# A change to a kernel

A Trainium2 kernel in Tile. Each change is traced through the code before it is run; then its result is given, and at the end why.

## The inputs

From the reference program:

~~~python
D_MODEL = 2048
BATCH = 1
SEQ = 256
DEPTH = 1
RMS_EPS = 1e-6
GLA_HEADS = 4
GLA_DK = D_MODEL // 2 // GLA_HEADS
GLA_DV = D_MODEL // GLA_HEADS
GLA_QK = GLA_HEADS * GLA_DK
GLA_V = GLA_HEADS * GLA_DV
GLA_GATE_RANK = 16
GLA_TAU = 16.0
GLA_CHUNK = 64
DSA_HEADS = 16
DSA_HEAD_DIM = 128
DSA_W = DSA_HEADS * DSA_HEAD_DIM
IDX_HEADS = 8
IDX_DIM = 64
IDX_TOPK_MAX = 256
DSA_QBLOCK = 64
ROPE_THETA = 500000.0
ROPE_FRACTION = 4
D_FF = -(-8 * D_MODEL // (3 * 256)) * 256
N_MOD = 6
IN_SPLITS = (GLA_QK, GLA_QK, GLA_V, GLA_V, GLA_GATE_RANK,
             DSA_W, DSA_W, DSA_W,
             IDX_HEADS * IDX_DIM, IDX_DIM, IDX_HEADS,
             D_MODEL, D_MODEL)
IN_WIDTH = sum(IN_SPLITS)
kernel_name = "hybrid_gla_dsa_gated_merge_adaln"
_drawn_inputs = setup_inputs
def setup_inputs(seed: int = 0) -> dict:
    key = jax.random.key(seed)
    ks = jax.random.split(key, 17)
    f32 = jnp.float32
    def dense(k, shape, fan_in):
        return jax.random.normal(k, shape, f32) * (fan_in ** -0.5)
    x = jax.random.normal(ks[0], (BATCH, SEQ, D_MODEL), f32)
    c = jax.random.normal(ks[1], (BATCH, D_MODEL), f32)
    positions = jnp.broadcast_to(jnp.arange(SEQ, dtype=jnp.int32)[None, :], (BATCH, SEQ))
    norm1_gain = 1.0 + 0.02 * jax.random.normal(ks[2], (DEPTH, D_MODEL), f32)
    norm2_gain = 1.0 + 0.02 * jax.random.normal(ks[3], (DEPTH, D_MODEL), f32)
    w_ada = dense(ks[4], (DEPTH, D_MODEL, N_MOD * D_MODEL), D_MODEL)
    b_ada = 0.02 * jax.random.normal(ks[5], (DEPTH, N_MOD * D_MODEL), f32)
    w_in = dense(ks[6], (DEPTH, D_MODEL, IN_WIDTH), D_MODEL)
    gla_gate_up = dense(ks[7], (DEPTH, GLA_GATE_RANK, GLA_QK), GLA_GATE_RANK)
    gla_gate_bias = 0.1 * jax.random.normal(ks[8], (DEPTH, GLA_QK), f32)
    gla_norm_gain = 1.0 + 0.02 * jax.random.normal(ks[9], (DEPTH, GLA_V), f32)
    w_branch_gla = dense(ks[10], (DEPTH, GLA_V, D_MODEL), GLA_V)
    w_branch_dsa = dense(ks[11], (DEPTH, DSA_W, D_MODEL), DSA_W)
    w_merge_out = dense(ks[12], (DEPTH, D_MODEL, D_MODEL), D_MODEL)
    w_ffn_gate_up = dense(ks[13], (DEPTH, D_MODEL, 2 * D_FF), D_MODEL)
    w_ffn_down = dense(ks[14], (DEPTH, D_FF, D_MODEL), D_FF)
    final_norm_gain = 1.0 + 0.02 * jax.random.normal(ks[15], (D_MODEL,), f32)
    return {"x": x, "c": c, "positions": positions,
            "norm1_gain": norm1_gain, "norm2_gain": norm2_gain,
            "w_ada": w_ada, "b_ada": b_ada, "w_in": w_in,
            "gla_gate_up": gla_gate_up, "gla_gate_bias": gla_gate_bias,
            "gla_norm_gain": gla_norm_gain, "w_branch_gla": w_branch_gla,
            "w_branch_dsa": w_branch_dsa, "w_merge_out": w_merge_out,
            "w_ffn_gate_up": w_ffn_gate_up, "w_ffn_down": w_ffn_down,
            "final_norm_gain": final_norm_gain}
def setup_inputs(seed=0):
    import zlib
    import numpy as np
    out = dict(_drawn_inputs(seed))
    spreads = {}
    factors = {'norm2_gain': 4.21, 'gla_gate_bias': 3.529, 'gla_norm_gain': 8.0, 'final_norm_gain': 2.745}
    for name, (base, spread) in spreads.items():
        noise = np.random.default_rng([zlib.crc32(name.encode()), seed]).standard_normal(out[name].shape)
        drawn = base * np.exp(spread * noise) if base else spread * noise
        out[name] = __import__('jax').numpy.asarray(drawn.astype(out[name].dtype))
    for name, factor in factors.items():
        out[name] = (out[name] * factor).astype(out[name].dtype)
    return out
~~~

## The kernel

This version passes the check below. Parts that the changes do not touch are left out, as marked.

~~~python
from collections import deque
from contextlib import ExitStack
import concourse.bass as bass
import concourse.tile as tile
from concourse import mybir
F32 = mybir.dt.float32
F32R = mybir.dt.float32r
I32 = mybir.dt.int32
AF = mybir.ActivationFunctionType
ALU = mybir.AluOpType
AX = mybir.AxisListType
PSUM = bass.MemoryType.PSUM
D = 2048
S = 256
KT = D // 128
DFF = 5632
EPS = 1e-6
C_Q, C_V, C_R, C_LR = 0, 2048, 4096, 6144
C_DQ, C_DK, C_DV, C_IDX, C_GA, C_GB = 6160, 8208, 10256, 12304, 12888, 14936
SMALL = (16, 8, 4, 2, 1)
RAW_BUFS = 3
EARLY_RAWS = 3
HL_BUFS = 4
AHEAD = 2
INIT_KTS = (4, 4, 4, 4)
ADA_DONE = 8
ADA_LEAD = (0, 2, 4)
MID = 2
NORM_STEPS = "p 01 11 p p 20 21 30 31"
NORM_DONE = "0000 1233 3333 4557 7777 7777"
SLOT = 3.6
ORDER = "d0 a0 a1 d1 a2 a3 d2 y0 y1 d3 y2 y3"
FF_PARTS = ((0, 4), (4, 4), (8, 3))
NEG = -1.0e30
FILL = -3.0e38
TAKEN = -3.4e38
TWO_PI_PARTS = (6.0, 0.25, 0.03125, 0.001953125, -1.7817820413768004e-05)
PI = 3.141592653589793
class Mm:
    def __init__(self, w, k0, nk, c0, nc, grp, first, last):
        self.w, self.k0, self.nk, self.c0, self.nc = w, k0, nk, c0, nc
        self.grp, self.first, self.last = grp, first, last
        self.by_token = self.defer = False
        self.home = ()
        self.ahead = AHEAD
class Grp:
    def __init__(self, act, evac, need=None, late=False, cost=0.6):
        self.act, self.evac, self.need, self.late, self.cost, self.ps = act, evac, need, late, cost, None
        self.mid = None
class Lr:
    pass
class Ada:
    def __init__(self, c0, nc, nseg, j0, nj, acc, pre=None):
        self.c0, self.nc, self.nseg, self.j0, self.nj, self.acc, self.pre = c0, nc, nseg, j0, nj, acc, pre
        self.by_seg = False
class Call:
    def __init__(self, fn):
        self.fn = fn
class Thread:
    def __init__(self):
        self.q, self.cur = deque(), None
    def add(self, gen):
        self.q.append(gen)
    def step(self):
        while True:
            if self.cur is None:
                if not self.q:
                    return None
                self.cur = self.q.popleft()
            try:
                return next(self.cur) or 0.0
            except StopIteration:
                self.cur = None
    def drain(self, until=lambda: False):
        while not until():
            if self.step() is None:
                return
def tile_layer(tc, x, c, positions, norm1_gain, norm2_gain, w_ada, b_ada, w_in, gate_up, gate_bias,
               gla_gain, w_gla, w_dsa, w_merge, w_ffn_up, w_ffn_down, final_gain, cst, out):
    nc = tc.nc
    pe, act, dve, pool, sp = nc.tensor, nc.scalar, nc.vector, nc.gpsimd, nc.sync
    with (
        tc.tile_pool(name="const", bufs=1) as cp,
        tc.tile_pool(name="stream", bufs=1) as stp,
        tc.tile_pool(name="big", bufs=1) as bp,
        tc.tile_pool(name="psum", bufs=1, space=PSUM) as pp,
        ExitStack() as late_pools,
        tc.manual_schedule(),
    ):
        early = ExitStack()
        wp = early.enter_context(tc.tile_pool(name="early", bufs=1))
        serial = [0]
        def name(s):
            serial[0] += 1
            return f"{s}_{serial[0]}"
        def psum_main():
            return pp.tile([128, 512], F32, tag="pm", bufs=4, name=name("pm"))
        def psum_aux():
            return pp.tile([128, 512], F32, tag="pa", bufs=3, name=name("pa"))
        def psum_held():
            return pp.tile([128, 512], F32, tag="ph", bufs=1, name=name("ph"))
        def g8(tag, dt=F32, shape=(128, D)):
            return bp.tile(list(shape), dt, tag=tag, bufs=1 if tag in ("gC", "gD") else 2, name=name(tag))
        def parts8(tag):
            return g8(tag, F32R, (128, 8, S))
        def hpair():
            return bp.tile([128, KT, 2, S], F32R, tag="h", bufs=1, name=name("h"))
        def work(tag, bufs, shape, dt=F32):
            return wp.tile(list(shape), dt, tag=tag, bufs=bufs, name=name(tag))
        def t4(tag):
            return work(tag, 4 if tag == "mm" else 1, [128, 2, 512])
        def t2(tag):
            return work(tag, 2, [128, 384])
        cc = cp.tile([128, 528], F32, name="cc")
        act.dma_start(cc, cst)
        ident, mask, invf = cc[:, 0:128], cc[:, 128:512], cc[:, 512:528]
        maskv = mask.rearrange("p (l t i) -> p l t i", l=6, t=2)
        craw = cp.tile([128, 16], F32, name="craw")
        sp.dma_start(craw, c.rearrange("(p j) -> p j", j=16))
        xs = [g8("gB") for _ in range(2)]
        for t in range(2):
            sp.dma_start(xs[t], x[t * 128:(t + 1) * 128, :])
        rows = work("rows", 1, [128, 2, 128])
        rows0, rows1 = rows[:, 0], rows[:, 1]
        act.dma_start(rows0[0:96, :], b_ada.rearrange("(r q) -> r q", q=128))
        act.dma_start(rows0[96:112, :], norm1_gain.rearrange("(r q) -> r q", q=128))
        act.dma_start(rows1[0:16, :], norm2_gain.rearrange("(r q) -> r q", q=128))
        act.dma_start(rows1[16:32, :], gla_gain.rearrange("(r q) -> r q", q=128))
        act.dma_start(rows1[32:40, :], gate_bias.rearrange("(r q) -> r q", q=128))
        posi = cp.tile([128, 2], I32, name="posi")
        act.dma_start(posi, positions.rearrange("(t p) -> p t", p=128), allow_slow_non_contiguous=True)
        ones = cp.tile([128, 128], F32, name="ones")
        pool.memset(ones, 1.0)
        half = cp.tile([128, 2], F32, name="half")
        pool.memset(half, -0.5)
        sc = cp.tile([128, 16], F32, name="sc")
        act.activation(sc, craw, AF.Silu)
        cols = cp.tile([128, 152], F32, name="cols")
        pcol = psum_aux()
        pe.transpose(pcol[:, 0:112], rows0[0:112, :], ident[0:112, 0:112])
        pe.transpose(pcol[:, 112:152], rows1[0:40, :], ident[0:40, 0:40])
        dve.tensor_copy(cols, pcol[:, 0:152])
        b_sh1, b_sc1, b_sh2, b_sc2 = (cols[:, i * 16:i * 16 + 16] for i in (0, 1, 3, 4))
        n1c, n2c, gngc, gbc = cols[:, 96:112], cols[:, 112:128], cols[:, 128:144], cols[:, 144:152]
        mods = cp.tile([128, 4, KT], F32, name="mods")
        A1, B1, A2, B2 = (mods[:, i, :] for i in range(4))
        posf = cp.tile([128, 2], F32, name="posf")
        ang = cp.tile([128, 2, 16], F32, name="ang")
        kf = cp.tile([128, 2, 16], F32, name="kf")
        sin = cp.tile([128, 2, 16], F32, name="sin")
        cos = cp.tile([128, 2, 16], F32, name="cos")
        def rope_tables():
            pool.tensor_copy(posf, posi)
            for t in range(2):
                dve.tensor_scalar_mul(ang[:, t], invf, posf[:, t:t + 1])
            dve.tensor_scalar(kf, ang, 1.0 / (2 * PI), 12582912.0, ALU.mult, ALU.add)
            dve.tensor_scalar_sub(kf, kf, 12582912.0)
            for part in TWO_PI_PARTS:
                dve.scalar_tensor_tensor(ang, kf, -part, ang, ALU.mult, ALU.add)
            dve.tensor_scalar_add(cos, ang, PI / 2)
# ... lines 161 to 166 left out
        def rstd_of(ss, n, k):
            pool.tensor_scalar(ss, ss, 1.0 / n, EPS, ALU.mult, ALU.add)
            pool.tensor_tensor(ss, ss, half[:, 0:k], ALU.pow)
        def mean_of_three(ss):
            pool.tensor_tensor(ss[:, :, 0], ss[:, :, 0], ss[:, :, 1], ALU.add)
            pool.tensor_tensor(ss[:, :, 0], ss[:, :, 0], ss[:, :, 2], ALU.add)
            pool.tensor_scalar(ss[:, :, 0], ss[:, :, 0], 1.0 / D, EPS, ALU.mult, ALU.add)
        def last_rstd(dst, ss, t):
            pool.tensor_scalar(dst, ss[:, t, 3:4], 1.0 / D, ss[:, t, 0:1], ALU.mult, ALU.add)
            pool.tensor_tensor(dst, dst, half[:, 0:1], ALU.pow)
        qa, qb, qc, qn = Thread(), Thread(), Thread(), Thread()
        state = {}
        h1 = hpair()
        def act_h(h):
            return lambda kt: (h[:, kt, 0, :], h[:, kt, 1, :])
        def act_g8(hi, lo):
            return lambda kt: (hi[kt // 8][:, kt % 8, :], lo[kt // 8][:, kt % 8, :])
        items = []
        def add_group(w, c0, ncol, grp, k0=0, nkt=KT, extra=None):
            for k in range(k0, k0 + nkt, 4):
                nk = min(4, k0 + nkt - k)
                items.append(Mm(w, k, nk, c0, ncol, grp, k == k0, k + nk == k0 + nkt))
                if extra:
                    extra()
        def by_token(at):
            items[at].defer = items[at + 1].by_token = True
        def load(it):
            if it.extra:
                raw = work("raw", EARLY_RAWS, [128, D])
            else:
                raw = stp.tile([128, D], F32, tag="raw", bufs=RAW_BUFS, name=name("raw"))
# ... lines 198 to 211 left out
        def pre_ada(it):
            if it.pre:
                it.pre()
            a = it.acc()
            segs = [slice(i, i + 1) for i in range(it.nseg)] if it.by_seg else [slice(0, it.nseg)]
            for g in segs:
                for j in range(it.nj):
# ... lines 219 to 224 left out
        def pre_mm(it, rests_last=False):
            it.hl = []
            if isinstance(it, Lr):
                it.both = (stp.tile([128, 1024], F32R, tag="hi", bufs=HL_BUFS, name=name("hi"))[:, 0:KT * 32]
                           .rearrange("p (k v n) -> p k v n", k=KT, v=2))
                hv, lv, src = it.both[:, :, 0], it.both[:, :, 1], it.raw[:, :, 0:16]
                act.copy(hv, src)
                dve.tensor_sub(lv, src, hv.bitcast(F32))
                yield
                return
# ... lines 235 to 238 left out
            for k in range(0, nk, per):
                src = it.raw[:, k:k + min(per, nk - k)]
                m = src.shape[1]
                if home:
                    hv, lv = (h[:, k:k + m] for h in home)
                else:
                    hv, lv = (stp.tile([128, 1024], F32R, tag=v, bufs=HL_BUFS, name=name(v))[:, 0:m * ncol]
                              .rearrange("p (k n) -> p k n", k=m) for v in ("hi", "lo"))
                act.copy(hv, src)
                it.hl.append((hv, lv))
                rests.append(lambda lv=lv, src=src, hv=hv: dve.tensor_sub(lv, src, hv.bitcast(F32)))
                if not rests_last:
                    rests.pop()()
# ... lines 252 to 255 left out
        def pre(its):
            gens = [(pre_ada if isinstance(it, Ada) else pre_mm)(it) for it in its]
            while gens:
                for g in gens[:]:
                    if next(g, gens) is gens:
                        gens.remove(g)
        def main(it):
            if isinstance(it, Lr):
                ps = psum_main()
                for kt in range(KT):
                    pe.matmul(ps[0:32], it.both[:, kt].rearrange("p v n -> p (v n)"),
                              h1[:, kt].rearrange("p a t -> p (a t)"), start=kt == 0, stop=kt == KT - 1)
                it.evac(ps)
                return
            g = it.grp
            if it.first:
                g.ps = [psum_main() for _ in range(2)]
                g.deferred = []
            parts = [(hv[:, k], lv[:, k]) for hv, lv in it.hl for k in range(hv.shape[1])]
            def products(it, parts, k, t):
                kt = it.k0 + k
                if g.need:
                    g.need(kt, t)
                xh, xl = g.act(kt)
                hv, lv = parts[k]
                o = g.ps[t][:, 0:it.nc]
                a, b = xh[:, t * 128:(t + 1) * 128], xl[:, t * 128:(t + 1) * 128]
                pe.matmul(o, a, hv, start=it.first and k == 0, stop=False)
                pe.matmul(o, a, lv, start=False, stop=False)
                pe.matmul(o, b, hv, start=False, stop=it.last and k == it.nk - 1)
            for k in range(it.nk):
                for t in range(1 if it.defer or it.by_token else 2):
# ... lines 288 to 304 left out
            def loads():
                nonlocal ld
                while ld < len(raws):
                    kind = raws[ld].extra
                    held = sum(it.extra == kind for it in raws[pr:ld])
                    if held >= (EARLY_RAWS if kind else RAW_BUFS):
                        return
                    load(raws[ld])
                    ld += 1
# ... lines 314 to 330 left out
            def pre_steps(**order):
                nonlocal pr, pre_mms
                yield from pre_mm(raws[pr], **order)
                pr += 1
                pre_mms += 1
                loads()
# ... lines 337 to 367 left out
        def first_norm():
            ss = cp.tile([128, 2, 4], F32, name="ss1")
            for t in range(2):
                for n in range(4):
                    junk = psum_main()
                    act.activation(junk, xs[t][:, n * 512:(n + 1) * 512], AF.Square, accum_out=ss[:, t, n:n + 1])
            s1 = cp.tile([128, 2, 2], F32, name="s1")
            pool.tensor_tensor(s1, ss[:, :, 0:2], ss[:, :, 2:4], ALU.add)
            pool.tensor_tensor(s1[:, :, 0], s1[:, :, 0], s1[:, :, 1], ALU.add)
            rstd_of(s1[:, :, 0], D, 2)
            for t in range(2):
                act.mul(xs[t], xs[t], s1[:, t, 0:1])
        def mod_columns(ps, n, A, B, bsc, bsh, gain):
            dve.tensor_tensor(B, ps[:, 0:n], bsh, ALU.add)
            dve.tensor_tensor(A, ps[:, n:2 * n], bsc, ALU.add)
            dve.scalar_tensor_tensor(A, A, 1.0, gain, ALU.add, ALU.mult)
        def modulated(kts, h, A, B, temp, on_act, between=None):
            for kt in kts:
                src = xs[kt // 8][:, (kt % 8) * S:(kt % 8 + 1) * S]
                tmp = temp()
                act.activation(h[:, kt, 0, :], src, AF.Identity, bias=B[:, kt:kt + 1], scale=A[:, kt:kt + 1])
                if on_act:
                    act.activation(tmp, src, AF.Identity, bias=B[:, kt:kt + 1], scale=A[:, kt:kt + 1])
                else:
                    dve.tensor_scalar(tmp, src, A[:, kt:kt + 1], B[:, kt:kt + 1], ALU.mult, ALU.add)
                if between:
                    between(kt)
                dve.tensor_sub(h[:, kt, 1, :], tmp, h[:, kt, 0, :].bitcast(F32))
        adac = bp.tile([128, D], F32, tag="acc", bufs=1, name="acc")
        def column_sums(blocks, dst):
            for i in range(0, len(blocks), 4):
                ps = psum_aux()
                part = blocks[i:i + 4]
                for j, b in enumerate(part):
                    pe.transpose(ps[:, j * 128:(j + 1) * 128], b, ident)
                dve.reduce_sum(dst[:, i:i + len(part)], ps[:, 0:len(part) * 128].rearrange("p (j c) -> p j c", c=128), AX.X)
        def transpose_x():
            pts = {}
            for k in range(0, KT, 2):
                pts[k] = psum_main() if k % 4 else psum_aux()
                for i in range(2):
                    for t in range(2):
                        pe.transpose(pts[k][:, i * S + t * 128:i * S + t * 128 + 128],
                                     xs[t][:, (k + i) * 128:(k + i + 1) * 128], ident)
                for w in sorted(pts):
                    if min(2 * w + 4, KT) <= k + 2:
                        act.copy(xs[w // 8][:, (w % 8) * S:(w % 8 + 2) * S], pts.pop(w))
        def init_columns(s, k0, nk):
            a2 = init_acc(s, nk)
            pc = cp.tile([128, 2 * nk], F32, name=name("pc"))
            column_sums([a2[:, seg, a * 128:(a + 1) * 128] for seg in range(2) for a in range(nk)], pc)
            kk = slice(k0, k0 + nk)
            mod_columns(pc, nk, A1[:, kk], B1[:, kk], b_sc1[:, kk], b_sh1[:, kk], n1c[:, kk])
        def init_modulate(k0, nk, on_act=True, between=None):
            modulated(range(k0, k0 + nk), h1, A1, B1, lambda: work("mod", 2, [128, S]), on_act, between)
        def first_slice():
            split = state["pre_steps"](rests_last=True)
            next(split)
            init_columns(*slices[0])
            init_modulate(*slices[0][1:], False, lambda kt: kt % 2 == 0 and next(split, None))
            next(split, None)
# ... lines 429 to 431 left out
        def init_evac(s, g):
            dst = (qk, vv, rr)[g // 4]
            o = (g % 4) * 512
            def f(ps):
                for t in range(2):
                    d = dst[t][:, o:o + 512]
                    if s == 0:
                        act.copy(d, ps[t])
                    else:
                        dve.tensor_tensor(d, d, ps[t], ALU.add)
            return f
        def init_acc(s, nk):
            w = nk * 128
            a = adac[:, (s % 2) * 1024:(s % 2) * 1024 + 2 * w] if w <= 512 else adac[:, 0:2 * w]
            return a.rearrange("p (s n) -> p s n", s=2)
        def init_ada(s, k0, nk):
            w = nk * 128
            nj = max(1, D // (2 * w))
            nj = 16 // -(-16 // nj)
            a = init_acc(s, nk)
            return [Ada(k0 * 128, w, 2, j0, nj, lambda: a) for j0 in range(0, 16, nj)]
# ... lines 453 to 457 left out
        def first_transposes():
            first_norm()
            transpose_x()
# ... lines 461 to 464 left out
        at = {}
# ... lines 466 to 480 left out
        def init_end():
            nonlocal wp
            early.close()
            wp = late_pools.enter_context(tc.tile_pool(name="work", bufs=1))
            rope_tables()
            state["gup"] = t4("fC")[0:32].rearrange("p a b -> p (a b)")
            for i in range(2):
                act.dma_start(state["gup"][i * 16:(i + 1) * 16], gate_up)
            state["at"] = work("AT", 1, [128, 3, 128])
            state["dg"] = work("dg", 1, [128, 2, 32])
            pool.memset(state["at"], 0.0)
            pool.memset(state["dg"], 0.0)
        items.append(Call(init_end))
        def lr_evac(ps):
            lrT = t2("PT")
            act.copy(lrT[0:32, 0:S], ps[0:32, 0:S])
            dve.tensor_tensor(lrT[0:16, 0:S], lrT[0:16, 0:S], ps[0:16, S:2 * S], ALU.add)
            state["lrT"] = lrT
            state["lr"] = True
            qa.add(gla())
# ... lines 501 to 505 left out
        def gla():
# ... lines 507 to 573 left out
            def small(pg, l, lhs, rhs):
                for kb in range(8):
                    o = pg[(kb % 4) * 32:(kb % 4) * 32 + 32, (l * 2 + kb // 4) * 32:(l * 2 + kb // 4) * 32 + 32]
                    for d in range(2):
                        cs = slice(d * S + kb * 32, d * S + kb * 32 + 32)
                        pe.matmul(o, lhs[:, cs], rhs[:, cs], start=d == 0, stop=d == 1)
            prep(0, pairs[0])
            yield 1.6
            for h in range(4):
                pg = psum_held()
                q_, k_ = qT[:, h * 512:(h + 1) * 512], kT[:, h * 512:(h + 1) * 512]
                for i, pair in enumerate(pairs):
                    if i < 2:
                        pb = psum_aux()
                    for l, s in enumerate(pair):
# ... lines 589 to 597 left out
                        elif s == 32:
                            for bl in range(4):
                                for d in range(2):
                                    o = d * S + bl * 64
                                    p0 = (bl % 2) * 64
                                    c0 = (bl // 2) * 32
                                    pe.matmul(pb[p0:p0 + 32, c0:c0 + 32], w[:, o:o + 32], w[:, o + 32:o + 64], start=d == 0, stop=d == 1)
                        else:
                            small(pg, SMALL.index(s), w, w)
                    if i == 0:
                        act.copy(at[:, 1, :], pb[:, 0:128])
                        act.copy(at[0:64, 0::2, 64:128], pb[0:64, 128:256].rearrange("p (t i) -> p t i", t=2))
                    if i == 1:
                        for p0 in (0, 64):
                            act.copy(at[p0:p0 + 32, 0::2, p0 + 32:p0 + 64], pb[p0:p0 + 32, 0:64].rearrange("p (t i) -> p t i", t=2))
                    if i == 3:
                        small(pg, 5, k_, q_)
                        for l in range(6):
                            dve.copy_predicated(dg, maskv[:, l].bitcast(I32), pg[:, l * 64:(l + 1) * 64].rearrange("p (t i) -> p t i", t=2))
                        for b in range(4):
                            r = slice(b * 32, b * 32 + 32)
                            dve.tensor_copy(at[r, 0::2, r], dg[r])
                        yield 1.4
# ... lines 621 to 623 left out
                    else:
                        prep(h, pairs[i + 1])
                        yield 1.6
                ss = work("ss", 2, [128, 2])
                hs[h] = ss
                vs = [vv[t][:, h * 512:(h + 1) * 512] for t in range(2)]
                po = [psum_aux() for _ in range(2)]
                pe.matmul(po[0], at[:, 0, :], vs[0], start=True, stop=True)
                pe.matmul(po[1], at[:, 1, :], vs[0], start=True, stop=False)
                pe.matmul(po[1], at[:, 2, :], vs[1], start=False, stop=True)
                for t in range(2):
                    r = rr[t][:, h * 512:(h + 1) * 512]
# ... lines 636 to 645 left out
            for h in range(4):
                for i in range(2):
                    ps = psum_aux()
                    for a in range(2):
                        for t in range(2):
                            o = h * 512 + (i * 2 + a) * 128
                            pe.transpose(ps[:, a * S + t * 128:a * S + t * 128 + 128], rr[t][:, o:o + 128], ident)
                    for a in range(2):
                        kt = h * 4 + i * 2 + a
                        g = gngc[:, kt:kt + 1]
                        hi, lo = oa[kt // 8][:, kt % 8, :], oa[2 + kt // 8][:, kt % 8, :]
                        act.mul(hi, ps[:, a * S:(a + 1) * S], g)
                        dve.scalar_tensor_tensor(lo, ps[:, a * S:(a + 1) * S], g, hi.bitcast(F32), ALU.mult, ALU.subtract)
                yield 1.6
            state["gla"] = True
        def scale_o(h):
            for t in range(2):
                r = rr[t][:, h * 512:(h + 1) * 512]
                dve.tensor_scalar_mul(r, r, hs[h][:, t:t + 1])
        def rope(v, nh, dh, rot, step):
            hf = rot // 2
            vt = v.rearrange("p t (h e) -> p t h e", e=dh)
            a, b = vt[:, :, :, 0:hf], vt[:, :, :, hf:rot]
            co, si = (w[:, :, ::step].unsqueeze(2).to_broadcast([128, 2, nh, hf]) for w in (cos, sin))
            tmp = work("rp", 1, [128, 2, 128])
            u, w = (tmp[:, i, 0:2 * nh * hf].rearrange("p (t h e) -> p t h e", t=2, h=nh) for i in range(2))
            pool.tensor_tensor(u, a, si, ALU.mult)
            pool.tensor_tensor(w, b, si, ALU.mult)
            pool.tensor_tensor(a, a, co, ALU.mult)
            pool.tensor_tensor(a, a, w, ALU.subtract)
            pool.tensor_tensor(b, b, co, ALU.mult)
            pool.tensor_tensor(b, b, u, ALU.add)
        ikw = cp.tile([128, 2, 72], F32, name="ikw")
        bias = cp.tile([128, 384], F32, name="bias")
        BT = ((0, 128), (128, 384))
        def idx_evac(g):
            def f(ps):
                if g == 0:
                    state["iq"] = t4("tm")
                iq = state["iq"]
                for t in range(2):
                    if g == 0:
                        act.copy(iq[:, t, 0:292], ps[t][:, 0:292])
                    else:
                        act.copy(iq[:, t, 292:512], ps[t][:, 0:220])
                        dve.tensor_copy(ikw[:, t], ps[t][:, 220:292])
                if g == 1:
                    qb.add(idx_transposes())
            return f
        def idx_transposes():
# ... lines 696 to 701 left out
            for i in range(2):
                ps = psum_aux()
                for a in range(2):
                    for t in range(2):
                        pe.transpose(ps[:, a * S + t * 128:a * S + t * 128 + 128],
                                     iq[:, t, (i * 2 + a) * 128:(i * 2 + a + 1) * 128], ident)
                dve.tensor_copy(iqT[:, i * 512:(i + 1) * 512], ps)
            ik2 = t4("mm")
            for t in range(2):
                for a in range(2):
                    pool.tensor_copy(ik2[:, t, a * 64:(a + 1) * 64], ikw[:, t, 0:64])
            yield 1.3
            ps = psum_aux()
            for t in range(2):
                pe.transpose(ps[:, t * 128:(t + 1) * 128], ik2[:, t, 0:128], ident)
            ikT = t2("PT")
            dve.tensor_copy(ikT[:, 0:S], ps[:, 0:S])
# ... lines 719 to 721 left out
        def idx(iqT, ikT):
            for h in range(8):
                ps = psum_aux()
                p0 = (h % 2) * 64
                for t, (a, b) in enumerate(BT):
                    o = (h // 2) * S + t * 128
                    pe.matmul(ps[:, a:b], iqT[p0:p0 + 64, o:o + 128], ikT[p0:p0 + 64, 0:b - a], start=True, stop=True)
                rl = t2("S")
                act.activation(rl[:, 0:384], ps[:, 0:384], AF.Relu, scale=0.125)
                for t, (a, b) in enumerate(BT):
                    w = ikw[:, t, 64 + h:65 + h]
                    if h == 0:
                        dve.tensor_scalar_mul(bias[:, a:b], rl[:, a:b], w)
                    else:
                        dve.scalar_tensor_tensor(bias[:, a:b], rl[:, a:b], w, bias[:, a:b], ALU.mult, ALU.add)
                if h % 2:
                    yield 1.4
            wk = t2("S")
            pool.affine_select(wk[:, 0:128], bias[:, 0:128], [[-1, 128]], ALU.is_ge, FILL, base=0, channel_multiplier=1)
            pool.affine_select(wk[:, 128:384], bias[:, 128:384], [[-1, 256]], ALU.is_ge, FILL, base=128, channel_multiplier=1)
            yield 0.1
            top = work("top", 2, [128, 8])
            for r in range(8):
                for a, b in BT:
                    dve.max(top, wk[:, a:b])
                    dve.match_replace(wk[:, a:b], top, wk[:, a:b], TAKEN)
                if r % 2:
                    yield 2.6
            dve.tensor_scalar(bias, wk[:, 0:384], TAKEN, -1.0, ALU.is_equal, ALU.add)
            dve.tensor_scalar_mul(bias, bias, -NEG)
            pool.affine_select(bias[:, 0:128], bias[:, 0:128], [[-1, 128]], ALU.is_ge, NEG, base=0, channel_multiplier=1)
            pool.affine_select(bias[:, 128:384], bias[:, 128:384], [[-1, 256]], ALU.is_ge, NEG, base=128, channel_multiplier=1)
            state["bias"] = True
            yield 0.8
        for g in range(2):
            add_group(w_in, C_IDX + g * 292, 292, Grp(act_h(h1), idx_evac(g)))
        seg_items = []
        accs = {}
        def seg_start(i):
            def f():
                if i == 0:
                    qa.drain(lambda: "gla" in state)
                elif i < 3:
                    reduce_columns(i - 1)
                accs["t"] = bp.tile([128, D], F32, tag="acc", bufs=1, name=name("acc"))
            return f
        def reduce_columns(i):
            dst, b = ((A2, b_sc2), (B2, b_sh2))[i]
            column_sums([accs["t"][:, a * 128:(a + 1) * 128] for a in range(KT)], dst)
            dve.tensor_tensor(dst, dst, b, ALU.add)
            if i == 0:
                dve.scalar_tensor_tensor(A2, A2, 1.0, n2c, ALU.add, ALU.mult)
        def bcast_row(tag, row):
            t = g8(tag)
            act.dma_start(t, row.unsqueeze(0).to_broadcast([128, D]))
            return t
        def reduce_rows(dst, n):
            o = slice(n * 512, (n + 1) * 512)
            ps = psum_aux()
            pe.matmul(ps, ones, accs["t"][:, o], start=True, stop=True)
            dve.tensor_tensor(dst[:, o], dst[:, o], ps, ALU.add)
        for i, seg in enumerate((4, 3, 2, 5)):
            for j in range(16):
                seg_items.append(Ada(seg * D, D, 1, j, 1, lambda: accs["t"].unsqueeze(1), seg_start(i) if j == 0 else None))
        every = [0]
        def spread(limit):
            def f():
                every[0] += 2
                if every[0] >= 3 and len(seg_items) > limit:
                    every[0] -= 3
                    items.append(seg_items.pop(0))
            return f
        heads = {}
        done_heads = [0]
        ob = {}
        def qk_evac(which, g):
            def f(ps):
                qb.drain()
                tm = t4("tm")
                for t in range(2):
                    if which == 0:
                        act.mul(tm[:, t], ps[t], 128 ** -0.5)
                    else:
                        dve.tensor_copy(tm[:, t], ps[t])
                qb.add(qk_transposes(which, g, tm))
            return f
        def qk_transposes(which, g, tm):
            rope(tm, 4, 128, 32, 1)
            yield 0.2
            yield 0.2
            qc.drain(lambda: done_heads[0] >= g * 4)
            dst = t4("fB" if which else "fA").rearrange("p a b -> p (a b)")
            heads[g, which] = dst
            for i in range(2):
                ps = psum_aux()
                for a in range(2):
                    for t in range(2):
                        pe.transpose(ps[:, a * S + t * 128:a * S + t * 128 + 128],
                                     tm[:, t, (i * 2 + a) * 128:(i * 2 + a + 1) * 128], ident)
                (act.copy if i else dve.tensor_copy)(dst[:, i * 512:(i + 1) * 512], ps)
                yield 0.4
        def v_evac(g):
            def f(ps):
                qc.drain(lambda: done_heads[0] >= g * 4)
                qa.drain(lambda: "z" in state)
                v = t4("fC")
                for t in range(2):
                    (act.copy if t else dve.tensor_copy)(v[:, t], ps[t])
                heads[g, 2] = v
                qc.add(attend(g))
            return f
        def attend(g):
            if g > 0:
                qa.drain(lambda: "gla" in state)
            ob[g] = g8(("gD", "gC", "gr", "gr")[g], F32R, (128, 4, 2, S))
            qb.drain(lambda: (g, 1) in heads and (g, 0) in heads)
            q, k, v = (heads.pop((g, i)) for i in range(3))
            pt = st = None
            for h in range(6):
                nst = npt = None
                if h < 4:
                    ps = psum_aux()
                    for t, (a, b) in enumerate(BT):
                        o = h * S + t * 128
                        pe.matmul(ps[:, a:b], q[:, o:o + 128], k[:, h * S:h * S + b - a], start=True, stop=True)
                    nst = t2("S")
                    dve.tensor_tensor(nst[:, 0:384], ps[:, 0:384], bias, ALU.add)
                    mx = work("mx", 2, [128, 2])
                    sm = work("sm", 2, [128, 2])
                    for t, (a, b) in enumerate(BT):
                        dve.reduce_max(mx[:, t:t + 1], nst[:, a:b], AX.X, negate=True)
                    for t, (a, b) in enumerate(BT):
                        act.activation(nst[:, a:b], nst[:, a:b], AF.Exp, bias=mx[:, t:t + 1], accum_out=sm[:, t:t + 1])
                if st is not None:
                    pq = psum_aux()
                    for i in range(3):
                        pe.transpose(pq[:, i * 128:(i + 1) * 128], st[:, i * 128:(i + 1) * 128], ident)
                    npt = t2("PT")
                    act.copy(npt[:, 0:384], pq[:, 0:384])
                if h < 4:
                    yield 1.3
# ... lines 863 to 865 left out
                if pt is not None:
                    po = psum_aux()
                    hh = h - 2
                    pe.matmul(po[:, 0:S], v[:, 0, hh * 128:(hh + 1) * 128], pt[:, 0:256], start=True, stop=False)
                    pe.matmul(po[:, 128:S], v[:, 1, hh * 128:(hh + 1) * 128], pt[:, 256:384], start=False, stop=True)
                    hi, lo = ob[g][:, hh, 0, :], ob[g][:, hh, 1, :]
                    act.copy(hi, po[:, 0:S])
                    dve.tensor_sub(lo, po[:, 0:S], hi.bitcast(F32))
                    done_heads[0] += 1
                st, pt = nst, npt
                yield 1.1
        def dsa_groups(g):
            ex = spread(16) if g >= 2 else None
            for which, c0 in ((0, C_DQ), (1, C_DK)):
                add_group(w_in, c0 + g * 512, 512, Grp(act_h(h1), qk_evac(which, g)), extra=ex)
            add_group(w_in, C_DV + g * 512, 512, Grp(act_h(h1), v_evac(g)), extra=ex)
        mm = {}
        mT = {}
        def gate_a_evac(n):
            def f(ps):
                mm[n] = t4("mm")
                for t in range(2):
                    act.activation(mm[n][:, t], ps[t], AF.Sigmoid)
            return f
        def y_a_evac(n):
            def f(ps):
                for t in range(2):
                    dve.tensor_tensor(mm[n][:, t], mm[n][:, t], ps[t], ALU.mult)
            return f
        def gate_b_evac(n):
            def f(ps):
                state["sg"] = t4(("fA", "fB")[n % 2])
                for t in range(2):
                    act.activation(state["sg"][:, t], ps[t], AF.Sigmoid)
            return f
        def y_b_evac(n):
            def f(ps):
                sg = state["sg"]
                for t in range(2):
                    dve.tensor_tensor(sg[:, t], sg[:, t], ps[t], ALU.mult)
                    dve.tensor_tensor(mm[n][:, t], mm[n][:, t], sg[:, t], ALU.add)
                qb.add(m_transposes(n))
            return f
        def split_transposes(src, kt0, dst):
            for i in range(2):
                ps = psum_aux()
                for a in range(2):
                    for t in range(2):
                        pe.transpose(ps[:, a * S + t * 128:a * S + t * 128 + 128],
                                     src[:, t, (i * 2 + a) * 128:(i * 2 + a + 1) * 128], ident)
                kt = kt0 + i * 2
                hi = dst[kt // 8][:, kt % 8:kt % 8 + 2, :].rearrange("p a t -> p (a t)")
                lo = dst[2 + kt // 8][:, kt % 8:kt % 8 + 2, :].rearrange("p a t -> p (a t)")
                act.copy(hi, ps)
                dve.tensor_sub(lo, ps, hi.bitcast(F32))
                yield 0.7
        def m_transposes(n):
            if n == 0:
                for i in range(4):
                    mT[i] = parts8("gA" if i < 2 else "gB")
            yield
            for cost in split_transposes(mm[n], n * 4, mT):
                state["mT"] = state.get("mT", 0) + 2
                yield cost
        act_oa = lambda kt: (oa[kt // 8][:, kt % 8, :], oa[2 + kt // 8][:, kt % 8, :])
        act_ob = lambda kt: (ob[kt // 4][:, kt % 4, 0, :], ob[kt // 4][:, kt % 4, 1, :])
        act_m = lambda kt: (mT[kt // 8][:, kt % 8, :], mT[2 + kt // 8][:, kt % 8, :])
        def gate_a_groups(n):
            add_group(w_in, C_GA + n * 512, 512, Grp(act_h(h1), gate_a_evac(n)))
        def y_a_groups(n):
            add_group(w_gla, n * 512, 512, Grp(act_oa, y_a_evac(n), lambda kt, t: qa.drain()), extra=spread(16))
        for kind, n in ORDER.split():
            {"d": dsa_groups, "a": gate_a_groups, "y": y_a_groups}[kind](int(n))
        for n in range(4):
            add_group(w_in, C_GB + n * 512, 512, Grp(act_h(h1), gate_b_evac(n)), extra=spread(16))
            add_group(w_dsa, n * 512, 512, Grp(act_ob, y_b_evac(n), lambda kt, t: qc.drain()), extra=spread(16))
        x1 = [None, None]
        late = {}
        def merge_start():
            for t in range(2):
                x1[t] = g8(("gC", "gD")[t])
                act.dma_start(x1[t], x[t * 128:(t + 1) * 128, :])
            late["h2"] = hpair()
            late["g1"] = bcast_row("gr", b_ada[2 * D:3 * D])
            late["g1_done"] = 0
            qb.add(g1_rows())
        items.append(Call(merge_start))
        ss2 = cp.tile([128, 2, 4], F32, name="ss2")
        def merge_token(n, t, ps):
            o = x1[t][:, n * 512:(n + 1) * 512]
            tmp = late["tmp"][:, t]
            dve.tensor_tensor(tmp, late["g1"][:, n * 512:(n + 1) * 512], ps[t], ALU.mult)
            dve.tensor_tensor(o, o, tmp, ALU.add)
            act.activation(ps[t], o, AF.Square, accum_out=ss2[:, t, n:n + 1])
        def merge_evac(n):
            def f(ps):
                if n == 3:
                    qn.step()
                    return
                qb.drain(lambda: late["g1_done"] > n)
                late["tmp"] = t4("fC")
                for t in range(2):
                    merge_token(n, t, ps)
                if n == 2:
                    mean_of_three(ss2)
            return f
        def merge_mid(ps):
            qb.drain()
            late["tmp"] = t4("fC")
            late["normed"] = -1
            qn.add(second_norm(ps))
            qn.step()
        def g1_rows():
            for n in range(4):
                reduce_rows(late["g1"], n)
                late["g1_done"] = n + 1
                yield 0.7
        def need_m(kt, t):
            if kt >= 12:
                qb.drain(lambda: state.get("mT", 0) > kt)
        for n in range(4):
            add_group(w_merge, n * 512, 512, Grp(act_m, merge_evac(n), need_m))
        by_token(-2)
        items[-1].grp.mid = merge_mid
        def second_norm(last):
            h2 = late["h2"]
            xn = [t4("mm") for n in range(4)]
            tmps = [t4(f) for f in ("fA", "fB")]
            s2 = cp.tile([128, 2], F32, name="s2")
            def rstd(t):
                last_rstd(s2[:, t:t + 1], ss2, t)
            def scale(n, t):
                dve.tensor_scalar_mul(xn[n][:, t], x1[t][:, n * 512:(n + 1) * 512], s2[:, t:t + 1])
            def transposes(n, t):
                ps = psum_aux()
                for a in range(4):
                    pe.transpose(ps[:, a * 128:(a + 1) * 128], xn[n][:, t, a * 128:(a + 1) * 128], ident)
                return ps
            def modulate(n, t, ps, a0, na):
                tmp = tmps[t][:, n % 2]
                for a in range(a0, a0 + na):
                    kt = n * 4 + a
                    src, dst = ps[:, a * 128:(a + 1) * 128], tmp[:, a * 128:(a + 1) * 128]
                    if t:
                        dve.tensor_scalar(dst, src, A2[:, kt:kt + 1], B2[:, kt:kt + 1], ALU.mult, ALU.add)
                    else:
                        act.activation(dst, src, AF.Identity, bias=B2[:, kt:kt + 1], scale=A2[:, kt:kt + 1])
                hi, lo = (h2[:, n * 4 + a0:n * 4 + a0 + na, v, t * 128:(t + 1) * 128] for v in range(2))
                tv = tmp.rearrange("p (a t) -> p a t", a=4)[:, a0:a0 + na]
                act.copy(hi, tv)
                return lambda: dve.tensor_sub(lo, tv, hi.bitcast(F32))
            merge_token(3, 0, last)
            rstd(0)
            scale(0, 0)
            ps = transposes(0, 0)
            scale(1, 0)
            ps1 = transposes(1, 0)
            split = state["pre_steps"]()
# ... lines 1024 to 1026 left out
            los = [modulate(0, 0, ps, a0, 2) for a0 in (0, 2)]
            lo = modulate(1, 0, ps1, 0, 4)
            yield
            los[0]()
            merge_token(3, 1, last)
            los[1]()
            rstd(1)
            lo()
            late["normed"] = 1
            yield
            split = state["pre_steps"]()
            lo = None
            done = 0
            todo = NORM_STEPS.split()
            steps = [(int(a[0]), int(a[1])) for a in todo if a != "p"]
            scale(*steps[0])
            for a in todo:
                if a == "p":
                    next(split, None)
                    continue
                n, t = steps[done]
                done += 1
                if done < 6:
                    scale(*steps[done])
                nlo = modulate(n, t, transposes(n, t), 0, 4)
                if lo:
                    lo()
                    late["normed"] = done
                    yield
                lo = nlo
            lo()
            late["normed"] = 7
            yield
        def need_h2(kt, t):
            n, k = divmod(kt, 4)
            qn.drain(lambda: late["normed"] >= int(NORM_DONE.split()[2 * t + n if n < 2 else n + 2][k]))
        act_h2 = lambda kt: (late["h2"][:, kt, 0, :], late["h2"][:, kt, 1, :])
        ff = {}
        def up_evac(which, n, kt0):
            def f(ps):
                if which == 0:
                    ff["a"] = t4(("fA", "fB")[n % 2])
                    for t in range(2):
                        act.activation(ff["a"][:, t], ps[t], AF.Silu)
                else:
                    a = ff["a"]
                    for t in range(2):
                        dve.tensor_tensor(a[:, t], a[:, t], ps[t], ALU.mult)
                    qb.add(ff_transposes(a, kt0))
            return f
        def ff_transposes(a, kt0):
            if kt0 == 0:
                late["act"] = [parts8("gA" if i < 2 else "gB") for i in range(4)]
                late["ready"] = 0
            yield
            for cost in split_transposes(a, kt0, late["act"]):
                late["ready"] += 2
                yield cost
        act_ff = lambda kt: (late["act"][kt // 8][:, kt % 8, :], late["act"][2 + kt // 8][:, kt % 8, :])
        def free_acc():
            qb.drain(lambda: late["g1_done"] > 3)
            return bp.tile([128, D], F32R, tag="acc", bufs=1, name=name("acc"))
        def g2_start():
            late["g2"] = bcast_row("gr", b_ada[5 * D:6 * D])
            late["fg"] = g8("gr")
            act.dma_start(late["fg"], final_gain.unsqueeze(0).to_broadcast([128, D]))
        def g2_rows():
            for n in range(4):
                reduce_rows(late["g2"], n)
                late["g2_done"] = n + 1
                yield 0.7
        def down_token(n, t, ps, last):
            c = slice(n * 512, (n + 1) * 512)
            o = x1[t][:, c]
            tmp = late["tmp"][:, t]
            dve.tensor_tensor(tmp, late["g2"][:, c], ps[t], ALU.mult)
            dve.tensor_tensor(o, o, tmp, ALU.add)
            if last:
                act.activation(ps[t], o, AF.Square, accum_out=ss3[:, t, n:n + 1])
                if n < 3:
                    pool.tensor_tensor(o, o, late["fg"][:, c], ALU.mult)
        s3 = cp.tile([128, 2], F32, name="s3")
        def final_token(t):
            s = s3[:, t:t + 1]
            last_rstd(s, ss3, t)
            for n, eng in enumerate((act.mul, dve.tensor_scalar_mul, act.mul, None)):
                c = slice(n * 512, (n + 1) * 512)
                o = x1[t][:, c]
                if eng:
                    eng(o, o, s)
                else:
                    dve.scalar_tensor_tensor(o, o, s, late["fg"][:, c], ALU.mult, ALU.mult)
                if n % 2:
                    c = slice((n - 1) * 512, (n + 1) * 512)
                    sp.dma_start(out[t * 128:(t + 1) * 128, c], x1[t][:, c])
        def down_evac(n, last):
            def f(ps):
                qb.drain(lambda: late["g2_done"] > n)
                late["tmp"] = t4("fC")
                for t in range(2):
                    down_token(n, t, ps, last)
                    if last and n == 3:
                        final_token(t)
                if last and n == 2:
                    mean_of_three(ss3)
            return f
        late["g2_done"] = 0
        ss3 = cp.tile([128, 2, 4], F32, name="ss3")
        for p, (g0, ng) in enumerate(FF_PARTS):
# ... lines 1136 to 1148 left out
            def need(kt, t, k0=g0 * 4, top=ng * 4 - 4):
                if kt - k0 >= top:
                    qb.drain(lambda: late["ready"] > kt - k0)
# ... lines 1152 to 1169 left out
_INS = [("x", (S, D)), ("c", (D,)), ("positions", (S,)), ("norm1_gain", (D,)), ("norm2_gain", (D,)),
# ... lines 1171 to 1173 left out
def kernel(**inputs):
    import numpy as _np
    import concourse.bacc as _bacc
    from concourse.bass_utils import run_bass_kernel_spmd as _run
    nc = _bacc.Bacc("TRN2", target_bir_lowering=False, num_devices=1)
    given = [(n, _np.ascontiguousarray(inputs[n]).reshape(s)) for n, s in _INS] + [("constants", constants())]
    arrays, args = {}, []
    for n, a in given:
        arrays[f"in_{n}_dram"] = a
        args.append(nc.dram_tensor(f"in_{n}_dram", a.shape, mybir.dt.from_np(a.dtype), kind="ExternalInput").ap())
    args.append(nc.dram_tensor("out_0_dram", (S, D), F32, kind="ExternalOutput").ap())
# ... lines 1185 to 1189 left out
~~~

## The check

Each version is built for the chip and then run in the instruction-level simulator with its race detector on. The run must end, and the outputs must be finite and agree with the reference within bounds. A version can fail by a data race, a semaphore race, a deadlock, NaN or inf, wrong values, a read of memory that it has not written, or a refusal by the build. The simulator fills memory that was never written with NaN and refuses most reads of bytes that still belong to an earlier tile. Tile gives a tile its slot at its first write; tiles of one tag take their slots in the order in which the code first writes them, while other ready work may be reordered; a deadlock over slots is found when the kernel is built.

## Change 1, to the kernel above

~~~diff
--- before.py
+++ after.py
@@ -129,8 +129,8 @@
         act.dma_start(rows1[32:40, :], gate_bias.rearrange("(r q) -> r q", q=128))
         posi = cp.tile([128, 2], I32, name="posi")
         act.dma_start(posi, positions.rearrange("(t p) -> p t", p=128), allow_slow_non_contiguous=True)
-        ones = cp.tile([128, 128], F32, name="ones")
-        pool.memset(ones, 1.0)
+        ones = cp.tile([128, 128], F32R, name="ones")
+        act.activation(ones, cc[:, 0:128], AF.Identity, bias=1.0, scale=0.0)
         half = cp.tile([128, 2], F32, name="half")
         pool.memset(half, -0.5)
         sc = cp.tile([128, 16], F32, name="sc")
@@ -775,11 +775,19 @@
             t = g8(tag)
             act.dma_start(t, row.unsqueeze(0).to_broadcast([128, D]))
             return t
-        def reduce_rows(dst, n):
-            o = slice(n * 512, (n + 1) * 512)
-            ps = psum_aux()
-            pe.matmul(ps, ones, accs["t"][:, o], start=True, stop=True)
-            dve.tensor_tensor(dst[:, o], dst[:, o], ps, ALU.add)
+        def reduce_rows(dst, done):
+            for n in range(4):
+                o = slice(n * 512, (n + 1) * 512)
+                both = work("tm", 1, [128, 2, 512], F32R)
+                hv, lv = both[:, 0], both[:, 1]
+                act.copy(hv, accs["t"][:, o])
+                dve.tensor_sub(lv, accs["t"][:, o], hv.bitcast(F32))
+                yield 0.7
+                ps = psum_aux()
+                pe.matmul(ps, ones, hv, start=True, stop=False)
+                pe.matmul(ps, ones, lv, start=False, stop=True)
+                dve.tensor_tensor(dst[:, o], dst[:, o], ps, ALU.add)
+                late[done] = n + 1
         for i, seg in enumerate((4, 3, 2, 5)):
             for j in range(16):
                 seg_items.append(Ada(seg * D, D, 1, j, 1, lambda: accs["t"].unsqueeze(1), seg_start(i) if j == 0 else None))
@@ -809,6 +817,7 @@
             rope(tm, 4, 128, 32, 1)
             yield 0.2
             yield 0.2
+            yield 0.1
             qc.drain(lambda: done_heads[0] >= g * 4)
             dst = t4("fB" if which else "fA").rearrange("p a b -> p (a b)")
             heads[g, which] = dst
@@ -924,6 +933,7 @@
                 for i in range(4):
                     mT[i] = parts8("gA" if i < 2 else "gB")
             yield
+            yield
             for cost in split_transposes(mm[n], n * 4, mT):
                 state["mT"] = state.get("mT", 0) + 2
                 yield cost
@@ -976,10 +986,7 @@
             qn.add(second_norm(ps))
             qn.step()
         def g1_rows():
-            for n in range(4):
-                reduce_rows(late["g1"], n)
-                late["g1_done"] = n + 1
-                yield 0.7
+            yield from reduce_rows(late["g1"], "g1_done")
         def need_m(kt, t):
             if kt >= 12:
                 qb.drain(lambda: state.get("mT", 0) > kt)
@@ -1091,10 +1098,7 @@
             late["fg"] = g8("gr")
             act.dma_start(late["fg"], final_gain.unsqueeze(0).to_broadcast([128, D]))
         def g2_rows():
-            for n in range(4):
-                reduce_rows(late["g2"], n)
-                late["g2_done"] = n + 1
-                yield 0.7
+            yield from reduce_rows(late["g2"], "g2_done")
         def down_token(n, t, ps, last):
             c = slice(n * 512, (n + 1) * 512)
             o = x1[t][:, c]
~~~

### Trace

1. The hunks, in order.
 - `ones` becomes an F32R [128,128] constant. ScalarE writes it as Identity of `cc[:, 0:128]` with scale 0.0 and bias 1.0, replacing a GpSimd memset.
 - `reduce_rows` becomes a generator over four 512-column slices. It adds a [128,2,512] F32R tile of tag "tm", a hi/lo split, two matmuls into one "pa" bank, and the counter `late[done]`.
 - `qk_transposes` gains a `yield 0.1`.
 - `m_transposes` gains a bare `yield`.
 - `g1_rows` and `g2_rows` delegate to `reduce_rows`.

2. Is the new `ones` equal to 1.0 everywhere, and written before use? ACTIVATE computes func(scale·in + bias), as the Trainium skill states for ScalarE, which also allows scale and bias as immediates. The input is the identity block: its transposes in the passing kernel only work if it holds finite zeros and ones. So 0·in + 1 = 1. `act.dma_start(cc, cst)` writes all 528 columns earlier in the code, and Tile puts the DMA wait before the activation. An F32R output from an Identity activation already occurs in `modulated`, where `h` is F32R. The value 1.0 has no low mantissa bits to lose. How the builder turns the float 1.0 into a bias operand is not printed, and no printed line shows it refusing one.

3. Who reads `ones`? The only printed reader is `pe.matmul(ps, ones, ...)` in `reduce_rows`. The old moving operand was F32; both new moving operands, `hv` and `lv`, are F32R, so each matmul has one operand dtype. The omitted regions might mention `ones`; nothing can be concluded about that.

4. Does the "tm" tile fit and is its slot free? `t4("tm")` gives bufs 1 and [128,2,512] F32, which is 4096 bytes per partition. The new tile has 2·512·4 = 4096 bytes and bufs 1, so the pool does not grow. `wp` is rebound by `init_end` to the "work" pool, long before the first `reduce_rows` runs.
 The earlier holders are `iq`, read in `idx_transposes`, and the `tm` tiles of `qk_transposes`; both generators sit on qb. `g1_rows` is added to the same FIFO in `merge_start`, after all of them. `Thread.step` takes the next generator only when the current one ends, so every earlier "tm" reader has been emitted before the first `act.copy(hv, ...)`. The slot wait therefore points backwards, and no cycle arises.

5. Do successive slices overwrite each other?
 - Trip n=0 writes hv and lv over columns 0..511 and yields. The next step emits two matmuls, the add, and `late[done] = 1`.
 - Trip n=1 then requests a new "tm" tile, whose first write waits for the two matmuls of n=0, already emitted.
 - Trip n=3 ends with columns 1536..2047 and done = 4.
 The suspended generator holds "tm" across a yield, but no printed later user of "tm" outside `reduce_rows` exists: merge uses "fC", the norm "mm", "fA" and "fB", the FF "fA", "fB" and "fC". The omitted FF lines cannot be checked for this tag.

6. Is the arithmetic right? `act.copy` rounds the sum into hv, and `dve.tensor_sub(lv, x, hv.bitcast(F32))` stores the remainder. Both are multiplied by exact ones and accumulated: first matmul `start=True, stop=False`, second `start=False, stop=True`. One accumulation group uses a whole fresh bank of 512 fp32, within the one-bank limit. The PSUM rule is met: the first clears the bits and overwrites, the second adds. No other group shares the bank, because the tile is 2 KiB. The add into `dst` reads one PSUM input and one SBUF input, which VectorE allows.

7. Do the counters still work? `late["g1_done"] = 0` is set in `merge_start`, and `late["g2_done"] = 0` before the FF loop. `late` is resolved when the generator runs. Formerly done rose in steps 1 to 4; now in steps 2 to 5. For `late["g1_done"] > n` with n=0, two steps suffice. For `> 3`, the fifth step sets 4 and then ends the generator. `step` goes on to the next one or returns None, and `drain` returns either way with the counter at 4. For `down_evac` n=3, the last add is emitted before the tmp multiply that reads `late["g2"]`.

8. Can `accs["t"]` be rebound while `g1_rows` still reads it? Segment 5 calls `seg_start(3)`, and every printed `spread(16)` holds those last 16 items back beyond the merge. `merge_mid` runs a full `qb.drain()` in the last merge group, so all g1 slices are emitted by then. `free_acc` also drains to `g1_done > 3` before taking the single "acc" slot. Once that tile is allocated, its first write waits for the copy and subtract of the old sum. The place where `g2_rows` is queued is omitted; its last read still comes no later than the drain in `down_evac`.

9. Could the extra yield in `qk_transposes` let a tile go stale? `qk_evac` begins with `qb.drain()`, so no second "tm" appears before the first is transposed. `attend` drains until both `(g, 0)` and `(g, 1)` are in `heads`. `heads[g, which]` is set before the two transpose blocks, but the drain ends only on a step boundary. With which=1 last in the FIFO, `heads` is filled in the step that also emits block i=0, and block i=1 may come after.
 That matters: step four now sets `heads[g,1]` and emits i=0, then yields 0.4, and the drain stops. `attend` reads k heads 0 and 1 (columns 0..511) first, and head 2 only two attend rounds later. In the old code the same state arose at step three.
 What makes i=1 appear in time is omitted from `run`. However, `v_evac` adds `attend` only after a whole V group of four items following `qk_evac(1, g)`, and head 2 is read two attend rounds later still; one small step of cost 0.1 likely changes this little.

10. Could the extra yield in `m_transposes` make a merge matmul read an unwritten `mT`? `need_m` drains only for kt ≥ 12. For kt 0..11, each of `m_transposes(0..2)` must be emitted before the merge item that reads its K-tiles. `m_transposes(2)` is queued at `y_b_evac(2)`; then the gate_b(3) and y_b(3) groups supply eight matmul items before merge. It now needs two free steps and two of 0.7, about 1.4 of cost plus one extra zero-cost step. The pacing in `run` is omitted, but eight items give ample room. For kt ≥ 12, `mT > kt` needs 14 or 16, and the counter rises only after the emitted split.

11. Forecast. No fault follows from the printed lines. The riskiest new access is the shared "tm" slot, closed by the qb FIFO order in `Thread.step` together with the release of each tile by matmuls already emitted. The remaining doubt lies in unseen queue pacing and the immediate bias. A pass is expected.

Verdict before the run: it passes the check (chance of passing: 82 in 100).

### Result

The version passed the check. It also gave the right result on a Trainium2 chip.

## Why change 1 passed

A near version deadlocked:

~~~text
DeadlockException: Deadlock detected!
Tile hi_1447_8611 (needed by I-8613, InstTensorCopy from kernel.py::782) is waiting for a slot of tag 'hi' of pool 'stream' (bufs=4); all of that tag's slots are held by hi_1436_8560, hi_1438_8564, hi_1442_8601, hi_1444_8605.
Tile raw_1462_8672 (needed by I-8673, InstDMACopy from kernel.py::211) is waiting for a slot of tag 'raw' of pool 'stream' (bufs=3); all of that tag's slots are held by raw_1434_8527, raw_1440_8568, raw_1446_8609.
If the tiles on a line above must be live at the same time, raise bufs= for their tag or give some of them another tag.
  line 1188, in kernel: with tile.TileContext(nc) as tc:
~~~

From that version to this one:

~~~diff
--- before.py
+++ after.py
@@ -779,5 +779,6 @@
             for n in range(4):
                 o = slice(n * 512, (n + 1) * 512)
-                hv, lv = (stp.tile([128, 1024], F32R, tag=v, bufs=HL_BUFS, name=name(v))[:, 0:512] for v in ("hi", "lo"))
+                both = work("tm", 1, [128, 2, 512], F32R)
+                hv, lv = both[:, 0], both[:, 1]
                 act.copy(hv, accs["t"][:, o])
                 dve.tensor_sub(lv, accs["t"][:, o], hv.bitcast(F32))
~~~

Deciding rule, from the message: a tile's first write waits until a slot of its tag in its pool is free, and a build-time deadlock follows if the release can only come from work behind that write.

The most breakable place is the hi/lo tile in `reduce_rows`. This version takes it with `both = work("tm", 1, [128, 2, 512], F32R)`. The printed users of that tag are `idx_evac` and `qk_evac`, whose readers sit earlier on `qb`. Each later trip waits only for the two matmuls of the trip before, already emitted. The size is 2·512·4 = 4096 bytes, as for `t4("tm")`.

The near version took `hv` and `lv` from `stp` tags `hi` and `lo` with `HL_BUFS` = 4, which `pre_mm` also uses for weights. Its message names `hi_1447_8611`, needed by I-8613 at `kernel.py::782`; counted from that hunk's start, this is `act.copy(hv, accs["t"][:, o])`. Four other `hi` tiles held every slot. Likely these were two weight items split ahead, two `hi` tiles each (a 1024-column tile holds 1024 / 512 = 2 of an item's four 512-column K-tiles), whose matmuls come behind the row sum's on TensorE; the message does not name the holders' readers. The waiting `raw_1462_8672` is likely a consequence. Only that line differs between the two versions.

The trace in hindsight. Step 4 decided it: it asked whether the "tm" slot is free and found every printed earlier reader ahead on `qb`; step 5 closed reuse across the four slices. Recounted: 4096 bytes in step 4, done rising in steps 2 to 5 in step 7, 14 or 16 in step 10. Steps 9 and 10 leaned on pacing in the omitted `run`, and step 2 left open how the builder takes `bias=1.0`. The pass settles that this build accepted the bias and that the pacing raised no fault in the simulator; the chip run gave the right result too. The trace did not contrast "tm" with the weight stream's tags.

To carry over. When a helper that can be emitted between weight splits and their matmuls gains a scratch tile, check who holds every slot of its tag at that moment; use a tag whose earlier readers are all emitted before it.
